# A change to a kernel

A Trainium2 kernel in Tile. Each change is traced through the code before it is run; then its result is given, and at the end why.

## The inputs

From the reference program:

~~~python
D_MODEL = 1024
BATCH = 1
SEQ = 256
DEPTH = 2
GRID_W = 64
ROPE_THETA = 500000.0
Q_BLOCK = 128
A_HEADS = 4
A_HEAD_DIM = 64
A_ROT = A_HEAD_DIM // 4
A_Q = A_HEADS * 2 * A_HEAD_DIM
A_K = A_HEADS * 2 * A_HEAD_DIM
A_V = A_HEADS * 2 * A_HEAD_DIM
B_HEADS = 8
B_NOPE = 64
B_ROPE = 32
B_V = 64
B_Q_RANK = 256
B_KV_RANK = 128
C_HEADS = 16
C_HEAD_DIM = 64
C_WIDTH = C_HEADS * C_HEAD_DIM
NA_ROWS = 8
NA_COLS = 16
N_GROUPS = 4
EXPERTS_PER_GROUP = 8
N_EXPERTS = N_GROUPS * EXPERTS_PER_GROUP
TOP_K = 2
D_EXPERT = 512
MOE_BLOCK = 128
DN_ALPHA = (2 * DEPTH) ** 0.25
DN_BETA = (8 * DEPTH) ** -0.25
LN_EPS = 1e-5
RMS_EPS = 1e-6
EVEN_IN = A_Q + A_K + A_V + B_Q_RANK + B_KV_RANK + B_ROPE
EVEN_SPLITS = (A_Q, A_Q + A_K, A_Q + A_K + A_V, A_Q + A_K + A_V + B_Q_RANK,
               A_Q + A_K + A_V + B_Q_RANK + B_KV_RANK)
EVEN_OUT = A_HEADS * 2 * A_HEAD_DIM + B_HEADS * B_V
N_EVEN = (DEPTH + 1) // 2
N_ODD = DEPTH // 2
DEPTH_2 = 1
D_MIX = D_MODEL
D_LRU = D_MIX // 2
def setup_inputs(seed=0):
    out = dict(first_inputs(seed))
    for name, value in second_inputs(seed + 1).items():
        if name != "x":
            out[name + "_2"] = value
    return out
def setup_inputs(seed=0):
    import zlib
    import numpy as np
    out = dict(_drawn_inputs(seed))
    spreads = {}
    factors = {'even_lam_k2': 3.211,
     'even_subln_g': 5.215,
     'even_q_norm_g': 8.0,
     'even_kv_norm_g': 8.0,
     'odd_rel_bias': 23.407,
     'b_router_group': 4.393,
     'b_router_expert': 6.351,
     'lru_gate_a_b_2': 31.081,
     'lru_gate_x_b_2': 8.0,
     'ret_norm_gain_2': 3.044,
     'ffn_conv_b_2': 4.514,
     'lru_norm_gain_2': 2.892,
     'norm2_gain_2': 3.235}
    for name, (base, spread) in spreads.items():
        noise = np.random.default_rng([zlib.crc32(name.encode()), seed]).standard_normal(out[name].shape)
        drawn = base * np.exp(spread * noise) if base else spread * noise
        out[name] = __import__('jax').numpy.asarray(drawn.astype(out[name].dtype))
    for name, factor in factors.items():
        out[name] = (out[name] * factor).astype(out[name].dtype)
    return out
~~~

## The kernel

This version passes the check below. Parts that the changes do not touch are left out, as marked.

~~~python
import math
from contextlib import ExitStack
import numpy as np
import concourse.bass as bass
import concourse.tile as tile
from concourse import mybir
from concourse.bass import ds
from concourse._compat import with_exitstack
F32 = mybir.dt.float32
F32R = mybir.dt.float32r
BF = mybir.dt.bfloat16
I32 = mybir.dt.int32
# ... lines 13 to 15 left out
ALPHA = 4.0 ** 0.25
LN_EPS = 1e-5
RMS_EPS = 1e-6
NSLOT = 9
# ... lines 20 to 27 left out
CA_W = _o
# ... lines 29 to 45 left out
def two_blocks(ctx, tc, I, out, dbg=None):
# ... lines 47 to 49 left out
    keep = ctx.enter_context(tc.tile_pool(name="keep", bufs=1))
    ringp = ctx.enter_context(tc.tile_pool(name="ring", bufs=NSLOT))
    tiny = ctx.enter_context(tc.tile_pool(name="tiny", bufs=2))
    ca = keep.tile([128, CA_W], F32, name="ca")
    rows = keep.tile([128, 256], F32, name="rows")
    res = keep.tile([128, 2, 1024], F32, name="res")
    thi = keep.tile([128, 8, 256], F32R, name="thi")
    tlo = keep.tile([128, 8, 256], F32R, name="tlo")
    def cav(n):
        o, w = CA[n]
        return ca[:, o:o + w]
    ident = cav("ident")
    nhalf = cav("nhalf")
    chunks = []
    def add_chunk(*loads):
        chunks.append(loads)
        return len(chunks) - 1
    def flat(n, i=None):
        a = I[n] if i is None else I[n][i]
# ... lines 69 to 80 stand in the diff
        for e in range(NE):
            for s in range(2):
                g = wg[l, e].rearrange("(p k) f -> p k f", k=8)[:, 4 * s:4 * s + 4, :]
                u = wu[l, e].rearrange("(p k) f -> p k f", k=8)[:, 4 * s:4 * s + 4, :]
                ix["gu", l, e, s] = add_chunk((slice(0, 2048), "p (k f) -> p k f", g),
                                              (slice(2048, 4096), "p (k f) -> p k f", u))
            d = wd[l, e].rearrange("(k p) d -> p k d", p=128)
            ix["dn", l, e] = add_chunk((slice(0, 4096), "p (k f) -> p k f", d))
    expert_chunks(0)
    for i in range(2):
        ix["odv", i] = flat("od_v", i)
    for i in range(5):
        ix["odq", i] = flat("od_qk", i)
    for i in range(2):
        ix["odo", i] = flat("od_o", i)
    expert_chunks(1)
    ix["cs"] = flat("cs")
    for i in (0, 2, 3, 4, 1, 5):
        ix["in2", i] = flat("in2", i)
    for i in range(2):
        ix["out2", i] = flat("out2", i)
    for i in range(6):
        ix["up", 2 * i] = flat("up", 2 * i)
        ix["down", i] = flat("down", i)
        ix["up", 2 * i + 1] = flat("up", 2 * i + 1)
    ring = {}
    state = {"next": 0, "hold": 0}
    def issue():
        k = state["next"]
        if k >= len(chunks):
            return
        state["next"] += 1
        t = ringp.tile([128, 4096], F32, tag="r", name=f"r{k}")
        for sl, pat, src in chunks[k]:
            d = t[:, sl]
            if pat:
                d = d.rearrange(pat, f=src.shape[2])
            nc.sync.dma_start(d, src)
        ring[k] = t
# ... lines 120 to 125 left out
    def scratch(name, dt=F32):
        return ringp.tile([128, 4096], dt, tag="r", name=name)
# ... lines 128 to 133 left out
    def view(t, o, shape):
        n = 1
        for s in shape:
            n *= s
        a = t[:, o:o + n]
        if len(shape) == 2:
            a = a.rearrange("p (a b) -> p a b", b=shape[1])
        elif len(shape) == 3:
            a = a.rearrange("p (a b c) -> p a b c", b=shape[1], c=shape[2])
        return a
    def dump(name, ap):
        if dbg is not None and name in dbg:
            nc.gpsimd.dma_start(dbg[name], ap)
    def mm3(o, ah, al, bh, bl, first, last):
        nc.tensor.matmul(o, ah, bh, start=first, stop=False)
        nc.tensor.matmul(o, ah, bl, start=False, stop=False)
        nc.tensor.matmul(o, al, bh, start=False, stop=last)
    def split(hi, lo, src):
        nc.scalar.activation(hi, src, AF.Copy)
        nc.vector.tensor_tensor(lo, src, hi.bitcast(F32), op=OP.subtract)
# ... lines 154 to 160 left out
    def bcast_row(ps_pool, name, dst):
        r = ROWS.index(name)
        for h in range(2):
            p = ps_pool.tile([128, 2, 256], F32, tag="b", name="bcp")
            for q in range(2):
                k = r * 4 + h * 2 + q
                nc.tensor.matmul(p[:, q, :], ident[:, k:k + 1].to_broadcast([128, 128]), rows,
                                 start=True, stop=True)
            nc.scalar.activation(dst[:, h * 512:(h + 1) * 512], p.rearrange("p a b -> p (a b)"), AF.Copy)
    def to_T(ps_pool, src, c):
        for g in range(2):
            p = ps_pool.tile([128, 4, 128], F32, tag="b", name="ttp")
            for k in range(4):
                kt = g * 4 + k
                nc.tensor.transpose(p[:, k, :], src[:, kt * 128:(kt + 1) * 128], ident)
            split(thi[:, g * 4:g * 4 + 4, c * 128:(c + 1) * 128],
                  tlo[:, g * 4:g * 4 + 4, c * 128:(c + 1) * 128], p)
    class Pieces:
        def __init__(self, pool, order, nb):
            self.pool, self.ready, self.todo, self.nb = pool, [], list(order), nb
            self.n = 0
            self.fill()
        def buf(self):
            if isinstance(self.pool, list):
                self.n += 1
                t = self.pool[self.n % len(self.pool)]
                return t[:, 0], t[:, 1]
            hi = self.pool.tile([128, 512], F32R, tag="whi", name="whi", bufs=self.nb)
            lo = self.pool.tile([128, 512], F32R, tag="wlo", name="wlo", bufs=self.nb)
            return hi, lo
        def fill(self):
            while self.todo and len(self.ready) < self.nb - 1:
                k, q, n, last = self.todo.pop(0)
                hi, lo = self.buf()
                split(hi[:, :n], lo[:, :n], ring[k][:, q:q + n])
                self.ready.append((hi[:, :n], lo[:, :n]))
                if last:
                    done(k)
        def next(self):
            r = self.ready.pop(0)
            self.fill()
# ... lines 202 to 218 stand in the diff
        for kt in range(8):
            hi, lo = P.next()
            for c in range(2):
                s = slice(c * 128, c * 128 + 128)
                mm3(outs[c], thi[:, kt, s], tlo[:, kt, s], hi, lo, kt == 0, kt == 7)
            if W:
                W.tick()
    def form2(P, o, W=None):
        for q in range(2):
            hi, lo = P.next()
            hv, lv = (a.rearrange("p (k f) -> p k f", k=4) for a in (hi, lo))
            for k in range(4):
                kt = 4 * q + k
# ... lines 232 to 253 stand in the diff
        nmu = tiny.tile([128, 2], F32, name="nmu")
        ss = tiny.tile([128, 2], F32, name="lnss")
        R = {}
        def add(c):
            for h in range(2):
                r = res[:, c, h * 512:(h + 1) * 512]
                v.scalar_tensor_tensor(r, r, scale, outs[c][h], op0=OP.mult, op1=OP.add, accum_out=sums[:, c, h:h + 1])
        def centre(c):
            v.tensor_scalar(nmu[:, c:c + 1], sums[:, c, 0:1], sums[:, c, 1:2], -1.0 / 1024, op0=OP.add, op1=OP.mult)
            nc.scalar.activation(junk, res[:, c, :], AF.Square, bias=nmu[:, c:c + 1], accum_out=ss[:, c:c + 1])
            v.scalar_tensor_tensor(u, res[:, c, :], nmu[:, c:c + 1], g, op0=OP.add, op1=OP.mult)
            R[c] = rstd_of(tiny, ss[:, c:c + 1], 1, 1.0 / 1024, LN_EPS, name="lnr")
        def fin(c):
            for h in range(2):
                f = slice(h * 512, h * 512 + 512)
                v.scalar_tensor_tensor(res[:, c, f], u[:, f], R[c], b[:, f], op0=OP.mult, op1=OP.add)
        add(0)
        centre(0)
        add(1)
        fin(0)
        centre(1)
        if then:
            then(0)
        fin(1)
        if then:
            then(1)
    xh = thi.rearrange("p a b -> p (a b)").rearrange("p (c k q) -> p c k q", c=2, k=8)
    xl = tlo.rearrange("p a b -> p (a b)").rearrange("p (c k q) -> p c k q", c=2, k=8)
    class Route:
        def __init__(self, l, bank, half):
            self.l, self.bank, self.half = l, bank, half
            t = lambda n, w, dt=F32: tiny.tile([128, 2, w], dt, name=n, bufs=1)
            self.L, self.E, self.A = t("rtL", 36), t("rtE", 32), t("rtA", 32, BF)
            self.gm, self.m1 = t("rtg", 1), t("rtm", 1)
        def logits(self, c):
            wr = cav("wr").rearrange("p (l k f) -> p l k f", l=2, k=8)[:, self.l]
            br = cav("br").rearrange("p (l f) -> p l f", l=2)[:, self.l]
# ... lines 291 to 305 left out
        def top(self, c):
            v = nc.vector
            t = lambda n, w: tiny.tile([128, w], F32, name=n)
            G, X = self.L[:, c, 0:4], self.L[:, c, 4:36]
            E, A = self.E[:, c], self.A[:, c]
            gm, m1 = self.gm[:, c], self.m1[:, c]
            v.tensor_tensor(self.L[:, c], self.o[c], self.br, op=OP.add)
            k4, km, pen = t("rt1", 4), t("rt2", 1), t("rt3", 4)
            v.tensor_reduce(gm, G, axis=AX.X, op=OP.max)
            v.scalar_tensor_tensor(k4, G, gm, cav("desc4"), op0=OP.is_equal, op1=OP.mult)
# ... lines 316 to 321 left out
            v.scalar_tensor_tensor(k, E, m1, cav("desc"), op0=OP.is_equal, op1=OP.mult)
# ... lines 323 to 326 left out
            v.scalar_tensor_tensor(k, k, m2, cav("desc"), op0=OP.is_equal, op1=OP.mult)
            v.tensor_reduce(km, k, axis=AX.X, op=OP.max)
            v.scalar_tensor_tensor(A, k, km, o1, op0=OP.is_equal, op1=OP.add)
        def gates(self):
# ... lines 331 to 335 left out
            for c in range(2):
                nc.scalar.activation(eg[:, c], self.L[:, c, 0:4], AF.Exp, bias=ng[:, c], accum_out=sg[:, c])
                nc.scalar.activation(W[:, c], self.E[:, c], AF.Exp, bias=nm[:, c])
            for c in range(2):
                v.tensor_tensor_reduce(out=W[:, c], in0=W[:, c], in1=self.A[:, c], scale=1.0, scalar=0.0,
                                       op0=OP.mult, op1=OP.add, accum_out=den[:, c])
            v.tensor_tensor(den, den, sg, op=OP.mult)
            v.reciprocal(den, den)
# ... lines 344 to 353 stand in the diff
        with ExitStack() as st:
            pool = st.enter_context(tc.tile_pool(name="ev", bufs=1))
            ps = st.enter_context(tc.tile_pool(name="evps", bufs=8, space=PSUM))
# ... lines 357 to 386 stand in the diff
            nc.vector.tensor_tensor(lp, lamv[:, 0:4:2, :], lamv[:, 1:4:2, :], op=OP.mult)
            ls = pool.tile([128, 2], F32, name="ls")
            nc.vector.tensor_reduce(ls, lp, axis=AX.X, op=OP.add)
            le = pool.tile([128, 2], F32, name="le")
            nc.scalar.activation(le, ls, AF.Exp)
            lam = pool.tile([128, 1], F32, name="lam")
            lam0 = 0.8 - 0.6 * math.exp(0.0)
            nc.vector.scalar_tensor_tensor(lam, le[:, 0:1], lam0, le[:, 1:2], op0=OP.add, op1=OP.subtract)
            def rope(dst, src, tab, nh, half, c):
                C = tab[:, c, 0, None, :].to_broadcast([128, nh, 2 * half])
                S = tab[:, c, 1, None, :].to_broadcast([128, nh, 2 * half])
                t = pool.tile([128, 2, nh * 2 * half], F32, tag=f"rope{half}", name="rope", bufs=2)
# ... lines 399 to 401 left out
                nc.vector.tensor_tensor(b, src, S, op=OP.mult)
                nc.vector.tensor_tensor(dst[:, :, 0:half], a[:, :, 0:half], b[:, :, half:], op=OP.add)
                nc.vector.tensor_tensor(dst[:, :, half:], a[:, :, half:], b[:, :, 0:half], op=OP.add)
            ta = cev("ropea").rearrange("p (c s d) -> p c s d", c=2, s=2)
            tb = cev("ropeb").rearrange("p (c s d) -> p c s d", c=2, s=2)
            def qk_evac(j, c, o):
                src = o.rearrange("p (h d) -> p h d", d=64)
                dst = qk_tok[:, j, c, :].rearrange("p (h d) -> p h d", d=64)
                nc.scalar.activation(dst[:, :, 16:], src[:, :, 16:], AF.Copy)
                rope(dst[:, :, 0:16], src[:, :, 0:16], ta, 8, 8, c)
            def qk_T(j, c):
                p = bank([4, 128], "qkp")
                for h in range(4):
                    nc.tensor.transpose(p[:, h, :], qk_tok[:, j, c, h * 128:(h + 1) * 128], ident)
                if c == 0:
                    nc.scalar.activation(qkT[:, j, :, c * 128:(c + 1) * 128], p, AF.Copy)
# ... lines 418 to 420 left out
            def d_scores(h):
                b = [bank([2, 256], f"sc{m}") for m in range(2)]
                for qc in range(2):
                    for m in range(2):
                        s = slice(m * 64, m * 64 + 64)
# ... lines 426 to 432 left out
            def d_soft(h):
                b, mx = SC.pop(h)
                e = ebuf[h % 2]
                s = pool.tile([128, 2, 2], F32, name="dsm", bufs=2)
                for m in range(2):
                    for qc in range(2):
                        nc.scalar.activation(e[:, m, qc, :], b[m][:, qc, :], AF.Exp, scale=0.125,
                                             bias=mx[:, m, qc:qc + 1], accum_out=s[:, m, qc:qc + 1])
                nc.vector.reciprocal(s, s)
                nc.vector.tensor_scalar(s[:, 1, :], s[:, 1, :], lam, None, op0=OP.mult)
                for qc in range(2):
                    nc.vector.tensor_scalar(e[:, 1, qc, :], e[:, 1, qc, :], s[:, 1, qc:qc + 1], None, op0=OP.mult)
                    nc.vector.scalar_tensor_tensor(e[:, 0, qc, :], e[:, 0, qc, :], s[:, 0, qc:qc + 1], e[:, 1, qc, :],
                                                   op0=OP.mult, op1=OP.subtract)
            WT = {}
            def d_T(h):
                e = ebuf[h % 2]
                p = bank([2, 256], "wT")
# ... lines 451 to 462 stand in the diff
                    for kc in range(2):
                        nc.tensor.matmul(od[qc][:, h, :], w[:, kc, qc * 128:(qc + 1) * 128],
                                         v_d[:, kc, h * 128:(h + 1) * 128], start=kc == 0, stop=kc == 1)
            lss = pool.tile([128, 2, 2], F32, name="lss")
            nc.vector.memset(cn[:, :, 384:448], 0.0)
            def l_norm(o):
                for c in range(2):
                    nc.scalar.activation(junk[:, 0:256], o[c][:, 0:256], AF.Square, scale=1.0 / 16, accum_out=lss[:, 0, c:c + 1])
                    nc.scalar.activation(junk[:, 0:128], o[c][:, 256:384], AF.Square, scale=128.0 ** -0.5, accum_out=lss[:, 1, c:c + 1])
                lr = rstd_of(pool, lss.rearrange("p a b -> p (a b)"), 4, 1.0, RMS_EPS, name="lrr")
                for c in range(2):
                    nc.vector.tensor_scalar(cn[:, c, 0:256], o[c][:, 0:256], lr[:, c:c + 1], None, op0=OP.mult)
                    nc.vector.tensor_scalar(cn[:, c, 256:384], o[c][:, 256:384], lr[:, 2 + c:3 + c], None, op0=OP.mult)
                    kr = cn[:, c, 448:480]
                    rope(kr[:, None, :], o[c][:, None, 384:416], tb, 1, 16, c)
                    nc.vector.tensor_copy(cn[:, c, 480:512], kr)
            def l_T(c):
                p = bank([4, 128], "cTp")
                for k in range(4):
                    nc.tensor.transpose(p[:, k, :], cn[:, c, k * 128:(k + 1) * 128], ident)
                s = slice(c * 128, c * 128 + 128)
                for k in range(2):
                    nc.scalar.activation(cT[:, k, s], p[:, k, :], AF.Copy, scale=cev("qn")[:, k:k + 1])
                nc.vector.tensor_scalar(cT[:, 2, s], p[:, 2, :], cev("kvn"), None, op0=OP.mult)
                nc.vector.tensor_copy(cT[:, 3, s], p[:, 3, :])
            def l_v(c):
                uv = ring[ix["lat"]][:, 2560:3072]
                p = bank([512], "lvp")
                nc.tensor.matmul(p, cT[:, 2, c * 128:(c + 1) * 128], uv, start=True, stop=True)
                nc.scalar.activation(v_l[:, c, :], p, AF.Copy)
            qtab = cev("qtab")[:, None, :].to_broadcast([128, 2, 256])
            def l_proj(g):
                lat = ring[ix["lat"]]
                uq, uk = view(lat, 0, [2, 8, 128]), view(lat, 2048, [8, 64])
                d = qkl[g % 2]
                nc.gpsimd.tensor_copy(d[64:128, 1], cT[64:128, 3:4, :].to_broadcast([64, 2, 256]))
                pq = bank([2, 256], "lqp")
                pk = bank([2, 256], "lkp")
                for i in range(2):
                    h = 2 * g + i
                    for k in range(2):
                        nc.tensor.matmul(pq[:, i, :], uq[:, k, h, :], cT[:, k, :], start=k == 0, stop=k == 1)
                    nc.tensor.matmul(pk[0:64, i, :], uk[:, h, :], cT[:, 2, :], start=True, stop=True)
                nc.vector.tensor_tensor(d[:, 0], pq, qtab, op=OP.mult)
                nc.scalar.activation(d[0:64, 1], pk[0:64], AF.Copy)
                if g == 3:
                    done(ix["lat"])
            def a_norm():
                dss = pool.tile([128, 8], F32, name="dss")
                for c in range(2):
                    for h in range(4):
                        nc.scalar.activation(junk[:, 0:128], od[c][:, h, :], AF.Square, accum_out=dss[:, c * 4 + h:c * 4 + h + 1])
                dr = rstd_of(pool, dss, 8, 1.0 / 128, RMS_EPS, post=1.0 - lam0, name="drr")
                for c in range(2):
                    nc.vector.tensor_tensor(a_tok[:, c, :].rearrange("p (h d) -> p h d", h=4), od[c],
                                            dr[:, c * 4:c * 4 + 4, None].to_broadcast([128, 4, 128]), op=OP.mult)
            def a_T(c):
                p = bank([4, 128], "aTp")
                for h in range(4):
                    nc.tensor.transpose(p[:, h, :], a_tok[:, c, h * 128:(h + 1) * 128], ident)
                hi, lo = (t[:, 0:4, c * 128:(c + 1) * 128] for t in (thi, tlo))
                nc.scalar.activation(hi, p, AF.Copy, scale=cev("subln"))
                g = cev("subln")
                for h in range(4):
                    nc.vector.scalar_tensor_tensor(lo[:, h, :], p[:, h, :], g, hi[:, h, :].bitcast(F32),
                                                   op0=OP.mult, op1=OP.subtract)
            LS = 96.0 ** -0.5
            lps = {}
            def l_scores(h):
                d = qkl[h // 2 % 2]
                b = bank([2, 256], "lsc")
                for qc in range(2):
                    nc.tensor.matmul(b[:, qc, :], d[:, 0, h % 2, qc * 128:(qc + 1) * 128], d[:, 1, h % 2, :], start=True, stop=True)
# ... lines 536 to 542 stand in the diff
                                         accum_out=s[:, qc:qc + 1])
                nc.vector.reciprocal(s, s)
# ... lines 545 to 551 stand in the diff
                        nc.tensor.transpose(p[:, kc, qc * 128:(qc + 1) * 128], e[:, qc, kc * 128:(kc + 1) * 128], ident)
                w = pool.tile([128, 2, 256], F32, tag="wTs", name="lpTs", bufs=2)
                if h % 2:
                    nc.scalar.activation(w, p, AF.Copy)
# ... lines 556 to 628 stand in the diff
                issue()
            dump("x1_0", res)
            return R
    R = even()
    if dbg is not None and "x1_0" in dbg:
        return
    def moe(l, R, gname, bname, keep_slots):
        with ExitStack() as st:
            pool = st.enter_context(tc.tile_pool(name=f"mo{l}", bufs=1))
            accp = st.enter_context(tc.tile_pool(name=f"acc{l}", bufs=1, space=PSUM))
            ps = st.enter_context(tc.tile_pool(name=f"mps{l}", bufs=2, space=PSUM))
            def bank(shape, name, tag="b", bufs=2):
                return ps.tile([128] + shape, F32, tag=tag, name=name, bufs=bufs)
            v = nc.vector
            A = R.A
            pp = bank([3, 32], "posp", "y", 1)
            ones = onesb.to_broadcast([128, 128])
            nc.tensor.matmul(pp[:, 0], trib, A[:, 0], start=True, stop=True)
            nc.tensor.matmul(pp[:, 1], ones, A[:, 0], start=True, stop=False)
            nc.tensor.matmul(pp[:, 1], trib, A[:, 1], start=False, stop=True)
            nc.tensor.matmul(pp[:, 2], ones, A[:, 0], start=True, stop=False)
            nc.tensor.matmul(pp[:, 2], ones, A[:, 1], start=False, stop=True)
# ... lines 651 to 658 left out
            def gates():
                W = R.gates()
# ... lines 661 to 666 left out
                nc.gpsimd.tensor_scalar(res, res, ALPHA, None, op0=OP.mult)
# ... lines 668 to 700 left out
            def gather(g, u, tag="b"):
# ... lines 702 to 705 left out
                for i in range(2):
                    kt = 2 * u + i
# ... lines 708 to 715 left out
            def gate_up(e):
# ... lines 717 to 719 left out
                for half in range(2):
                    t = ring[ix["gu", l, e, half]].rearrange("p (m k f) -> p m k f", m=2, k=4)
                    for k in range(4):
                        kt = half * 4 + k
# ... lines 724 to 740 left out
                v.tensor_scalar(t, p, cav("slot"), None, op0=OP.is_equal)
# ... lines 742 to 767 left out
            def overflow():
# ... lines 769 to 778 left out
                with tc.If(n > CAP):
                    for c in range(2):
# ... lines 781 to 787 left out
                        with tc.For_i(0, NE, 1) as e:
                            wg = I["w_gate"][l][ds(e, 1)].rearrange("o (p k) f -> (o p) k f", k=8)
                            wu = I["w_up"][l][ds(e, 1)].rearrange("o (p k) f -> (o p) k f", k=8)
                            wd = I["w_down"][l][ds(e, 1)].rearrange("o (k p) f -> (o p) k f", p=128)
                            v.tensor_copy(oc, over[:, c, ds(e, 1)])
                            for fh in range(2):
                                fs = slice(fh * 256, fh * 256 + 256)
# ... lines 795 to 816 left out
            gb = None
            for e in range(NE):
                if e == NE - 1 - (keep_slots - 1) // 3:
                    state["hold"] = keep_slots
                if e % 4 == 0 and e + 4 >= NE:
                    gb = pool.tile([128, 2, 1024], F32, tag="xg", name="gb", bufs=2)
# ... lines 823 to 846 left out
    def odd():
        with ExitStack() as st:
# ... lines 849 to 851 left out
            def bank(shape, name):
                return ps.tile([128] + shape, F32, tag="b", name=name)
# ... lines 854 to 856 left out
            ohi, olo = view(s2, 0, [8, 256]), view(s2, 2048, [8, 256])
# ... lines 858 to 861 left out
            P = Pieces(pool, order + whole(ix["odo", 0]) + whole(ix["odo", 1]), 5)
# ... lines 863 to 870 left out
            QK, S, PT, ops = {}, {}, {}, {}
# ... lines 872 to 883 left out
            def soft(h):
                b = S.pop(h)
                sb = pool.tile([128, 2, 4, 40], F32, name="ssb", bufs=2)
# ... lines 887 to 904 left out
            def pT(h):
# ... lines 906 to 912 left out
                nc.scalar.activation(w, p, AF.Copy)
                PT[h] = w
            def outp(h):
                w = PT.pop(h)
# ... lines 917 to 919 left out
                s = slice((h % 2) * 64, (h % 2) * 64 + 64)
                for kc in range(2):
                    nc.tensor.matmul(o[s], V[:, kc, h * 64:(h + 1) * 64], w[:, kc, :], start=kc == 0, stop=kc == 1)
                if h % 2 == 1:
                    i = h // 2
                    hi, lo = (t[:, i, :].rearrange("p (r c q) -> p c r q", r=4, c=2) for t in (ohi, olo))
                    split(hi, lo, o.rearrange("p (c r q) -> p c r q", c=2, r=4))
            for hf in range(2):
                o = [bank([512], "vp") for _ in range(2)]
                form1(P, o, W)
                for c in range(2):
                    nc.scalar.activation(V[:, c, hf * 512:(hf + 1) * 512], o[c], AF.Copy)
            L = lambda f, *a: (lambda: f(*a))
            for i in range(8):
                q = pool.tile([128, 2, 256], F32, name="qk", bufs=2)
                o = bank([256], "qp")
                form2(P, o, W)
                nc.scalar.activation(q[:, 0].rearrange("p (c r q) -> p c r q", c=2, r=4),
                                     o.rearrange("p (r c q) -> p c r q", r=4, c=2), AF.Copy, scale=0.125)
                o = bank([256], "kp")
                form2(P, o, W)
                v.tensor_copy(q[:, 1], o)
                QK[i] = q
                at = W.i + 2
                h = 2 * i
                W.add(at, L(scores, i))
                if i:
                    W.add(at, lambda h=h: (soft(h), outp(h - 2)), lambda h=h: (soft(h + 1), outp(h - 1)))
                else:
                    W.add(at, L(soft, 0), L(soft, 1))
# ... lines 950 to 961 stand in the diff
            R.top(1)
            for _ in range(2):
                issue()
            dump("x1_1", res)
            return R
    R = odd()
    if dbg is not None and "x1_1" in dbg:
        return
    moe(1, R, "ln2_g1", "ln2_b1", 6)
    if dbg is not None and "x2_1" in dbg:
        return
    def rms_T(pool, ps, gname, g, u, junk):
# ... lines 974 to 976 left out
        for c in range(2):
            nc.scalar.activation(junk, res[:, c, :], AF.Square, accum_out=ss[:, c:c + 1])
        r = rstd_of(pool, ss, 2, 1.0 / 1024, RMS_EPS, name="rmr")
        for c in range(2):
            nc.vector.scalar_tensor_tensor(u[:, c, :], res[:, c, :], r[:, c:c + 1], g, op0=OP.mult, op1=OP.mult)
            to_T(ps, u[:, c, :], c)
    def mixer2(pool):
        with ExitStack() as st:
            ps = st.enter_context(tc.tile_pool(name="m2ps", bufs=8, space=PSUM))
            v = nc.vector
            def bank(shape, name):
                return ps.tile([128] + shape, F32, tag="b", name=name)
            s = [scratch(f"m{i}") for i in range(4)]
# ... lines 990 to 993 left out
            xpad = view(s[0], 0, [4, 259])
            xc = view(s[0], 1036, [4, 256])
            gl = view(s[0], 2060, [4, 256])
            ta, th, tx, av = (view(s[1], 1024 * i, [4, 256]) for i in range(4))
            qr, kr = (view(s[2], 1024 * i, [4, 256]) for i in range(2))
            vv = view(s[2], 2048, [2, 512])
# ... lines 1000 to 1003 left out
            P = Pieces(wb2, [x for i in (0, 2, 3, 4, 1, 5) for x in whole(ix["in2", i])]
# ... lines 1005 to 1038 left out
            L = lambda f, *a: (lambda: f(*a))
# ... lines 1040 to 1068 left out
            def lru_ss():
                o = bank([256], "ssb")
                ones = cav("ones").to_broadcast([128, 128])
# ... lines 1072 to 1130 left out
            for i in range(4):
                o = bank([256], "xl")
                form2(P, o, W)
                lru_conv(i, o)
                W.add(W.i + 3, L(lru_gate, i), L(lru_a, i))
            for n in range(8):
                o = bank([256], "qk")
                form2(P, o, W)
                raw[n] = pool.tile([128, 256], F32, name="raw", bufs=3)
                nc.scalar.activation(raw[n], o, AF.Copy)
                W.add(W.i + 1, L(rot, n))
                if n == 2:
                    W.add(W.i, L(lru_in, 0), L(lru_in, 1), lru_sqrt)
                if n >= 5:
                    W.add(W.i + 1, L(scores, n - 5))
            W.add(W.i + 2, L(scores, 3))
            for i in range(4):
                W.add(W.i, L(lru_scan, i))
            o = [bank([512], "vp") for _ in range(2)]
            form1(P, o, W)
            for c in range(2):
                nc.scalar.activation(vv[:, c, :], o[c], AF.Copy)
            for h in range(4):
                W.add(W.i + 1, L(ret_out, h))
            W.add(W.i, L(ret_norm, 0), L(ret_norm, 1), L(ret_scale, 0), L(ret_scale, 1))
            for i in range(4):
                o = bank([256], "gl")
                form2(P, o, W)
                nc.scalar.activation(gl[:, i, :], o, AF.Gelu_apprx_tanh)
                W.add(W.i + 1, L(lru_z, i))
            W.add(W.i + 2, lru_ss)
            o = [bank([512], "gp") for _ in range(2)]
            form1(P, o, W)
            W.flush()
            for i in range(4):
                split(thi[:, i, :], tlo[:, i, :], th[:, i, :])
            for c in range(2):
                nc.scalar.activation(gs[:, c, :], o[c], AF.Silu)
# ... lines 1169 to 1179 stand in the diff
                    v.tensor_tensor(r, r, wo[c][h], op=OP.add)
            dump("h2", res)
            rms_T(pool, ps, None, g, u, junk)
            for _ in range(4):
                issue()
    def ffn(pool):
        with ExitStack() as st:
# ... lines 1187 to 1195 left out
            for p in range(25):
                if p < 24:
                    order += whole(ix["up", p // 2])[4 * (p % 2):4 * (p % 2) + 4]
                if p:
                    i = (p - 1) % 4
                    order += whole(ix["down", (p - 1) // 4])[2 * i:2 * i + 2]
            P = Pieces(wb2, order, 7)
            M = {}
            def up(p):
                t = []
                for j in range(2):
                    o = ps.tile([128, 256], F32, tag="b", name="up")
                    form2(P, o)
# ... lines 1209 to 1212 left out
                    t.append(a)
                nc.scalar.activation(t[0], t[0], AF.Gelu_apprx_tanh)
                v.tensor_tensor(t[0], t[0], t[1], op=OP.mult)
                hi = pool.tile([128, 256], F32R, name="mhi", bufs=2)
                lo = pool.tile([128, 256], F32R, name="mlo", bufs=2)
                split(hi, lo, t[0])
                M[p] = (hi, lo)
            def dn(p):
                hi, lo = M.pop(p)
# ... lines 1222 to 1253 left out
def layout(v):
# ... lines 1255 to 1300 left out
    for i in range(2):
        start = np.clip(i * 32 + (p % 32)[:, None] - 8, 0, 48)
        kc = i * 24 + np.arange(40)[None, :]
# ... lines 1304 to 1322 left out
    R = np.zeros((128, 256), f)
# ... lines 1324 to 1367 left out
def kernel(**inputs):
# ... lines 1369 to 1372 left out
    I = {k: nc.dram_tensor(k, a.shape, mybir.dt.from_np(a.dtype), kind="ExternalInput").ap() for k, a in arrays.items()}
# ... lines 1374 to 1378 left out
~~~

## The check

Each version is built for the chip and then run in the instruction-level simulator with its race detector on. The run must end, and the outputs must be finite and agree with the reference within bounds. A version can fail by a data race, a semaphore race, a deadlock, NaN or inf, wrong values, a read of memory that it has not written, or a refusal by the build. The simulator fills memory that was never written with NaN and refuses most reads of bytes that still belong to an earlier tile. Tile gives a tile its slot at its first write; tiles of one tag take their slots in the order in which the code first writes them, while other ready work may be reordered; a deadlock over slots is found when the kernel is built.

## Change 1, to the kernel above

~~~diff
--- before.py
+++ after.py
@@ -69,12 +69,11 @@
         w = a.shape[1]
         return add_chunk((slice(0, w), None, a))
     ix = {}
+    ix["ev", 3] = add_chunk(*((slice(832 * i, 832 * i + 832), None, I["ev_in4"][:, 832 * i:832 * i + 832]) for i in range(4)))
+    ix["lat"] = flat("ev_lat")
     for i in range(3):
-        if i == 2:
-            ix["ev", 3] = flat("ev_in4")
         ix["ev", i] = flat("ev_in", i)
-    ix["lat"] = flat("ev_lat")
-    for i in range(2):
+    for i in (1, 0):
         ix["evo", i] = flat("ev_o", i)
     def expert_chunks(l):
         wg, wu, wd = I["w_gate"], I["w_up"], I["w_down"]
@@ -202,17 +201,19 @@
             return r
     class Weave:
         def __init__(self):
-            self.i, self.q = 0, []
-        def add(self, at, *fns):
+            self.i, self.q = 0, {}
+        def add(self, at, *fns, q=0):
             for f in fns:
-                self.q.append((at, f))
+                self.q.setdefault(q, []).append((at, f))
         def tick(self):
             self.i += 1
-            if self.q and self.q[0][0] <= self.i:
-                self.q.pop(0)[1]()
+            for q in self.q.values():
+                if q and q[0][0] <= self.i:
+                    q.pop(0)[1]()
         def flush(self):
-            while self.q:
-                self.q.pop(0)[1]()
+            for q in self.q.values():
+                while q:
+                    q.pop(0)[1]()
     def whole(k, n=512):
         return [(k, q * n, n, q == 7) for q in range(8)]
     def form1(P, outs, W=None):
@@ -232,22 +233,24 @@
                 mm3(o, hv[:, k], lv[:, k], thi[:, kt], tlo[:, kt], kt == 0, kt == 7)
             if W:
                 W.tick()
-    def form_out(P, outs, half, ah, al, W=None):
-        def mm(c, kt, h, w):
+    def form_out(P, outs, rows, first, last, W=None):
+        def mm(c, k, h, w):
             s = slice(c * 128, c * 128 + 128)
-            mm3(outs[c][h], ah[:, kt, s], al[:, kt, s], *w, kt == 0, kt == 7)
-        for kt in range(4 * half, 4 * half + 4 - 2 * half):
+            mm3(outs[c][h], rows[k][0][:, s], rows[k][1][:, s], *w, first and k == 0, last and k == 3)
+        for k in range(2 if last else 4):
             for h in range(2):
                 w = P.next()
                 for c in range(2):
-                    mm(c, kt, h, w)
+                    mm(c, k, h, w)
                 if W:
                     W.tick()
-        if half:
+        if last:
             w = [P.next() for _ in range(4)]
             for c in range(2):
                 for i in range(4):
-                    mm(c, 6 + i // 2, i % 2, w[i])
+                    mm(c, 2 + i // 2, i % 2, w[i])
+    def rows_of(hi, lo, half):
+        return [(hi[:, k], lo[:, k]) for k in range(4 * half, 4 * half + 4)]
     def add_norm(outs, scale, u, g, b, junk, then=None):
         v = nc.vector
         sums = tiny.tile([128, 2, 2], F32, name="sums")
@@ -344,10 +347,9 @@
             for c in range(2):
                 v.tensor_scalar(W[:, c], W[:, c], den[:, c], None, op0=OP.mult)
             return W
-    nc.sync.dma_start(res[:, 0, :], I["x"][0:128, :])
-    nc.sync.dma_start(res[:, 1, :], I["x"][128:256, :])
-    nc.scalar.dma_start(ca, I["ca"])
-    nc.scalar.dma_start(rows, I["rows"])
+    nc.sync.dma_start(ident, I["ca"][:, 0:128])
+    for c in range(2):
+        nc.sync.dma_start(res[:, c, :], I["x"][c * 128:(c + 1) * 128, :])
     trib = keep.tile([128, 128], BF, name="trib")
     onesb = keep.tile([128, 1], BF, name="onesb")
     def even():
@@ -357,30 +359,33 @@
             def bank(shape, name):
                 return ps.tile([128] + shape, F32, tag="b", name=name)
             ce = pool.tile([128, CE_W], F32, name="ce")
-            nc.scalar.dma_start(ce, I["ce"])
             def cev(n):
                 o, w = CE[n]
                 return ce[:, o:o + w]
-            sa = scratch("sa")
-            sb = scratch("sb")
-            for _ in range(NSLOT - 2):
+            sa, sb, sc = scratch("sa"), scratch("sb"), scratch("sc")
+            so = scratch("so", F32R)
+            issue()
+            nc.sync.dma_start(ce, I["ce"])
+            nc.sync.dma_start(ca[:, 128:], I["ca"][:, 128:])
+            for _ in range(NSLOT - 5):
                 issue()
+            nc.sync.dma_start(rows, I["rows"])
             qk_tok = view(sa, 0, [2, 2, 512])
+            ebuf = [view(sa, 1024 * i, [2, 2, 256]) for i in range(2)]
             qkT = view(sa, 2048, [2, 4, 256])
-            cT = view(sa, 0, [4, 256])
-            v_l = view(sa, 1024, [2, 512])
-            qkl = [view(sa, 2048 + 1024 * i, [2, 2, 256]) for i in range(2)]
-            v_d = view(sb, 0, [2, 512])
-            a_tok = v_d
-            cn = view(sb, 1024, [2, 512])
-            ebuf = [view(sb, 2048 + 1024 * i, [2, 2, 256]) for i in range(2)]
+            v_d = a_tok = view(sb, 0, [2, 512])
+            v_l = view(sb, 1024, [2, 512])
+            cn = view(sb, 2048, [2, 512])
+            elat = [view(sb, 2048 + 512 * i, [2, 256]) for i in range(4)]
+            cT = view(sc, 0, [4, 256])
+            qkl = [view(sc, 1024 + 1024 * i, [2, 2, 256]) for i in range(2)]
+            lhi, llo = view(so, 0, [4, 256]), view(so, 1024, [4, 256])
+            wd = [view(sc, 3072 + 512 * i, [2, 256]) for i in range(2)]
             junk = pool.tile([128, 256], F32, name="junk")
             for c in range(2):
                 to_T(ps, res[:, c, :], c)
-            nc.vector.tensor_copy(trib, cav("tri"))
-            nc.vector.tensor_copy(onesb, cav("ones"))
-            P = Pieces(pool, whole(ix["ev", 0]) + whole(ix["ev", 1]) + whole(ix["ev", 3], 416) + whole(ix["ev", 2])
-                       + whole(ix["evo", 0]) + whole(ix["evo", 1]), 5)
+            P = Pieces(pool, whole(ix["ev", 3], 416) + whole(ix["ev", 0]) + whole(ix["ev", 1]) + whole(ix["ev", 2])
+                       + whole(ix["evo", 1]) + whole(ix["evo", 0]), 5)
             W = Weave()
             lamv = cev("lam").rearrange("p (a b) -> p a b", b=64)
             lp = junk[:, 0:128].rearrange("p (a b) -> p a b", b=64)
@@ -451,12 +456,10 @@
                 for qc in range(2):
                     for kc in range(2):
                         nc.tensor.transpose(p[:, kc, qc * 128:(qc + 1) * 128], e[:, 0, qc, kc * 128:(kc + 1) * 128], ident)
-                w = pool.tile([128, 2, 256], F32, name="wTs", bufs=2)
-                nc.scalar.activation(w, p, AF.Copy)
-                WT[h] = w
+                nc.scalar.activation(wd[h % 2], p, AF.Copy)
             od = []
             def d_out(h):
-                w = WT.pop(h)
+                w = wd[h % 2]
                 if not od:
                     od.extend(bank([4, 128], f"od{c}") for c in range(2))
                 for qc in range(2):
@@ -536,7 +539,7 @@
                 mx = pool.tile([128, 2], F32, name="lmx", bufs=2)
                 nc.vector.tensor_reduce(mx, b, axis=AX.X, op=OP.max)
                 nc.vector.tensor_scalar(mx, mx, -LS, None, op0=OP.mult)
-                e = ebuf[h % 2][:, h // 2 % 2]
+                e = elat[h % 4]
                 s = pool.tile([128, 2], F32, name="lsm", bufs=2)
                 for qc in range(2):
                     nc.scalar.activation(e[:, qc, :], b[:, qc, :], AF.Exp, scale=LS, bias=mx[:, qc:qc + 1],
@@ -545,7 +548,7 @@
                 for qc in range(2):
                     nc.vector.tensor_scalar(e[:, qc, :], e[:, qc, :], s[:, qc:qc + 1], None, op0=OP.mult)
             def l_pT(h):
-                e = ebuf[h % 2][:, h // 2 % 2]
+                e = elat[h % 4]
                 p = bank([2, 256], "lpT")
                 for qc in range(2):
                     for kc in range(2):
@@ -556,73 +559,51 @@
                 else:
                     nc.vector.tensor_copy(w, p)
                 WT[h] = w
-            def l_out(h):
-                w = WT.pop(h)
-                if h % 2 == 0:
-                    lps[h // 2] = bank([256], "lop")
-                o = lps[h // 2]
-                s = slice((h % 2) * 64, (h % 2) * 64 + 64)
+            def l_out(g):
+                o = bank([256], "lop")
+                w = [WT.pop(2 * g + i) for i in range(2)]
                 for kc in range(2):
-                    nc.tensor.matmul(o[s], v_l[:, kc, h * 64:(h + 1) * 64], w[:, kc, :], start=kc == 0, stop=kc == 1)
-                if h % 2 == 1:
-                    split(thi[:, 4 + h // 2, :], tlo[:, 4 + h // 2, :], o)
+                    for i in range(2):
+                        h = 2 * g + i
+                        nc.tensor.matmul(o[i * 64:i * 64 + 64], v_l[:, kc, h * 64:(h + 1) * 64], w[i][:, kc, :],
+                                         start=kc == 0, stop=kc == 1)
+                split(lhi[:, g, :], llo[:, g, :], o)
             L = lambda f, *a: (lambda: f(*a))
+            B = lambda *fs: (lambda: [f() for f in fs])
+            o = [bank([416], "hl") for _ in range(2)]
+            form1(P, o, W)
+            nc.vector.tensor_copy(trib, cav("tri"))
+            nc.vector.tensor_copy(onesb, cav("ones"))
+            l_norm(o)
+            S, T, O, PR = (lambda h: L(l_scores, h)), (lambda h: L(l_pT, h)), (lambda g: L(l_out, g)), (lambda g: L(l_proj, g))
+            W.add(W.i + 3, B(L(l_T, 0), L(l_T, 1)))
+            W.add(W.i + 5, B(PR(0), L(l_v, 0)), B(S(0), L(l_v, 1)), S(1), PR(1), T(0), S(2), T(1), B(S(3), O(0)),
+                  PR(2), T(2), S(4), T(3), B(S(5), O(1)), PR(3), T(4), S(6), T(5), B(S(7), O(2)), T(6), T(7), O(3))
             for j in range(2):
                 o = [bank([512], "hq") for _ in range(2)]
                 form1(P, o, W)
                 for c in range(2):
                     qk_evac(j, c, o[c])
-                W.add(W.i + 3, L(qk_T, j, 0), L(qk_T, j, 1))
-            W.add(W.i + 4, L(d_scores, 0), L(d_soft, 0), L(d_scores, 1), L(d_soft, 1), L(d_T, 0))
-            o = [bank([416], "hl") for _ in range(2)]
-            form1(P, o, W)
-            l_norm(o)
-            W.add(W.i + 2, L(d_T, 1), L(d_scores, 2), L(d_soft, 2), L(d_scores, 3), L(l_T, 0), L(l_T, 1))
+                W.add(W.i + 3 - j, L(qk_T, j, 0), L(qk_T, j, 1), q=1)
+            D = lambda h: B(L(d_scores, h), L(d_soft, h))
+            W.add(W.i + 4, D(0), D(1), L(d_T, 0), D(2), L(d_T, 1), q=1)
             o = [bank([512], "hv") for _ in range(2)]
             form1(P, o, W)
             for c in range(2):
                 nc.scalar.activation(v_d[:, c, :], o[c], AF.Copy)
+            W.add(W.i + 1, D(3), L(d_out, 0), L(d_T, 2), L(d_out, 1), L(d_T, 3), L(d_out, 2), L(d_out, 3), a_norm, q=1)
+            W.add(0, B(L(a_T, 0), L(a_T, 1)), q=1)
+            mo = [[bank([512], "mo") for _ in range(2)] for _ in range(2)]
+            form_out(P, mo, rows_of(lhi, llo, 0), True, False, W)
             W.flush()
-            l_proj(0)
-            d_soft(3)
-            d_out(0)
-            d_out(1)
-            d_T(2)
-            for c in range(2):
-                l_v(c)
-            l_scores(0)
-            d_T(3)
-            d_out(2)
-            l_scores(1)
-            l_proj(1)
-            d_out(3)
-            a_norm()
-            l_pT(0)
-            l_scores(2)
-            l_out(0)
-            for c in range(2):
-                a_T(c)
-            gb = view(sb, 2048, [2, 1024])
-            mo = [[bank([512], "mo") for _ in range(2)] for _ in range(2)]
-            for h in range(1, 8):
-                W.add(0, L(l_pT, h))
-                if h == 1:
-                    W.add(0, L(l_proj, 2))
-                if h == 3:
-                    W.add(0, L(l_proj, 3))
-                if h + 2 < 8:
-                    W.add(0, L(l_scores, h + 2))
-                W.add(0, L(l_out, h))
-            for _ in range(4):
-                W.tick()
-            form_out(P, mo, 0, thi, tlo, W)
-            W.flush()
+            for _ in range(2):
+                issue()
+            gb = view(sa, 0, [2, 1024])
             bcast_row(ps, "ln1_g0", gb[:, 0, :])
             bcast_row(ps, "ln1_b0", gb[:, 1, :])
-            dump("catT", thi.bitcast(F32))
-            form_out(P, mo, 1, thi, tlo)
+            form_out(P, mo, rows_of(thi, tlo, 0), False, True)
             R = Route(0, bank, lambda: pool.tile([128, 2, 256], F32, tag="wTs", name="xT", bufs=2))
-            add_norm(mo, ALPHA, sa[:, 0:1024], gb[:, 0, :], gb[:, 1, :], sa[:, 1024:2048], R.logits)
+            add_norm(mo, ALPHA, sa[:, 2048:3072], gb[:, 0, :], gb[:, 1, :], sa[:, 3072:4096], R.logits)
             R.top(0)
             R.top(1)
             for _ in range(2):
@@ -950,12 +931,12 @@
                 W.add(at, lambda h=h: (pT(h), pT(h + 1)))
             mo = [[bank([512], "mo") for _ in range(2)] for _ in range(2)]
             W.add(0, L(outp, 14), L(outp, 15))
-            form_out(P, mo, 0, ohi, olo, W)
+            form_out(P, mo, rows_of(ohi, olo, 0), True, False, W)
             W.flush()
             gb = view(s1, 2048, [2, 1024])
             bcast_row(ps, "ln1_g1", gb[:, 0, :])
             bcast_row(ps, "ln1_b1", gb[:, 1, :])
-            form_out(P, mo, 1, ohi, olo)
+            form_out(P, mo, rows_of(ohi, olo, 1), False, True)
             R = Route(1, bank, lambda: pool.tile([128, 2, 256], F32, tag="pTs", name="xT", bufs=2))
             add_norm(mo, ALPHA, s1[:, 0:1024], gb[:, 0, :], gb[:, 1, :], s1[:, 1024:2048], R.logits)
             R.top(0)
@@ -1169,11 +1150,11 @@
                 W.add(W.i + 2, L(ret_gate, c))
             W.add(W.i + 2, L(ret_T, 0), L(ret_T, 1))
             wo = [[bank([512], "wo") for _ in range(2)] for _ in range(2)]
-            form_out(P, wo, 0, thi, tlo, W)
+            form_out(P, wo, rows_of(thi, tlo, 0), True, False, W)
             W.flush()
             bcast_row(ps, "n2", g)
             bcast_row(ps, "fin", fing)
-            form_out(P, wo, 1, thi, tlo)
+            form_out(P, wo, rows_of(thi, tlo, 1), False, True)
             for c in range(2):
                 for h in range(2):
                     r = res[:, c, h * 512:(h + 1) * 512]
~~~

### Trace

1. The hunks in the diff's order.
 (a) Chunk order becomes ev3 (four column loads of 832), lat, ev0, ev1, ev2, evo1, evo0.
 (b) `Weave` keeps a dict of queues. One entry per queue is popped per tick.
 (c) `form_out` takes a list of four rows plus first/last flags, and `rows_of` is new.
 (d) `ident`, `x`, the rest of `ca`, `ce` and `rows` now load on sync, in a new order.
 (e) `even` has four scratch tiles (sa, sb, sc, so) of tag "r" and new views in them. `trib`/`onesb` are filled later.
 (f) `d_T` writes `wd[h % 2]`. `l_scores` and `l_pT` use `elat[h % 4]`.
 (g) `l_out(g)` handles two heads in one PSUM bank and splits into `lhi`/`llo`.
 (h) The schedule uses two queues. The latent half of the output projection goes first, and two `issue()` calls are added.
 (i) odd and mixer2 call `form_out` with the new arguments.

2. Chunk widths. 4*832 = 3328 = 8*416, which matches `whole(ix["ev", 3], 416)`. The first `issue()` takes ev3 and `range(NSLOT - 5)` takes four more: lat, ev0, ev1, ev2. `Pieces` starts with ev3, which is in `ring`. With nb = 5, four pieces stand ready, so the last piece of the n-th chunk is split at next number 8n-4. That gives done(ev3) at next 4, ev0 at 12, ev1 at 20, ev2 at 28, evo1 at 36 and evo0 at 44. The body of `done` is left out. Taken as one issue per done, evo1 is issued at next 4 and evo0 at next 12, both long before their pieces are split.

3. Ticks. form1 on ev3 ends at W.i = 8. Queue 0 then runs:
 - 11: both l_T. 13: PR0 and l_v0. 14: S0 and l_v1. 15: S1. 16: PR1.
 - 17: T0. 18: S2. 19: T1. 20: S3 and O0. 21: PR2. 22: T2. 23: S4. 24: T3.
 - 25: S5 and O1. 26: PR3. 27: T4. 28: S6. 29: T5. 30: S7 and O2. 31: T6. 32: T7. 33: O3.

 Queue 1 runs:
 - 19 and 20: qk_T(0,·). 26 and 27: qk_T(1,·).
 - 28: D0. 29: D1. 30: dT0. 31: D2. 32: dT1.
 - 33: D3. 34: d_out0. 35: dT2. 36: d_out1. 37: dT3. 38: d_out2. 39: d_out3. 40: a_norm.
 - Both a_T come in the flush.

 The j = 1 add is made at W.i = 24 with `W.i + 3 - j` = 26, as used above.

4. Does the early `form_out` read `lhi` before `l_out` writes it? Its ticks are 33 to 40, two per row. Row 0 is read before tick 33, and O0 ran at 20. Rows 1 and 2 come from O1 at 25 and O2 at 30. Row 3 is first read after tick 38, and O3 ran at 33. The margin for row 3 is five ticks, so every row exists when read.

5. Views in sa. `qk_tok` and the two `ebuf` views both cover 0..2047. The first write of `ebuf` is D0 at 28; the last read of `qk_tok` is qk_T(1,1) at 27. D2 rewrites ebuf0 at 31 after dT0 at 30, and D3 rewrites ebuf1 at 33 after dT1 at 32. `qkT` at 2048..4095 is last read by D3. After the flush, `gb` takes 0..2047 and add_norm's u and junk take 2048..4095, where nothing is live.

6. Views in sb. v_d is 0..1023, v_l 1024..2047, cn 2048..3071, and elat four times 512 from 2048 to 4095. elat0 and elat1 overlie cn. cn is last read by l_T at 11, and S0 writes at 14. S4 (23), S5 (25), S6 (28) and S7 (30) follow T0 (17), T1 (19), T2 (22) and T3 (24). `a_tok = v_d` is written by a_norm at 40, after d_out3 at 39. v_d is evacuated after tick 32, before d_out0 at 34.

7. Views in sc and so. cT is 0..1023, qkl 1024..3071, wd 3072..4095. PR2 at 21 rewrites qkl0 after S1 at 15, and PR3 at 26 rewrites qkl1 after S3 at 20. wd0 is written at 30, read at 34, rewritten at 35, read at 38. wd1 is written at 32, read at 36, rewritten at 37, read at 39. lhi and llo are disjoint F32R halves of 1024, and matmul pairs them with F32R pieces. The l_pT tiles of tag "wTs" have two buffers: T0 and T1 are consumed by O0 at 20 before T2 at 22, and likewise up to O3 at 33.

8. Slots of tag "r", in order of first write:
 - 1 to 5: the five chunks. 6: sb (the cn memset). 7: evo1. 8: sc (tick 11). 9: evo0 (next 12). 10: sa (qk_evac after tick 16, needs ev3 free).
 - 11: the chunk at next 20. 12: so (O0 at tick 20). Could tile 12 wait for ever? Three releases are needed, and ev3, ev0 and ev1 are fully split by next 20.
 - 13: the issue from done(lat) in PR3 at tick 26; lat's last reads precede it. 14: from ev2 at next 28. 15: from evo1 at next 36.
 - 16 and 17: the two new issues. sb, sc and so are all dead once the flush is emitted, so three slots serve two tiles.
 - 18: from evo0. 19 and 20: the remaining dead slot, then sa after add_norm.

 No waiter depends on a later tile. The issue total is 5+7+2+2 = 16, and the old one was 7+7+2 = 16, so the experts find the same ring state.

9. PSUM. `l_out` keeps two groups open in one bank, one on partitions 0..63 and one on 64..127. Does the second start wipe the first group's bits? The Trainium skill's PSUM page says a start clears the bank only over the 32-partition quadrants written, and that groups in different quadrants are independent. Quadrants 0,1 and 2,3 are disjoint. Both contract over 128 partitions, so no second row tile appears.

10. Bank count, 8 of tag "b". Around ticks 33 and 34: mo takes four, od two, and O3, D3's pair and the dT banks rotate through the rest. Each rotating bank is evacuated inside its own callable, so later first writes wait only on earlier work. od first appears at tick 34 and is read at 40.

11. `form_out` indices. first with k = 0 starts and last with k = 3 stops. The non-last call covers rows 0..3 with eight pieces. The last call covers rows 0 and 1, then four held pieces for rows 2 and 3, when `todo` is empty and nothing refills their buffers. In even, evo1 pairs with the latent rows and evo0 with `thi[:, 0:4]`, the old pairing in another order. a_T overwrites thi only after all form1 calls are emitted. odd and mixer2 pass halves 0 and 1 with unchanged pairing.

12. `Weave` with one queue pops exactly as before. A callable that adds to queue 0 during the loop finds its key present, so the dict does not grow.

13. Loads. `ident` takes `I["ca"][:, 0:128]`, and `ca[:, 128:]` brings the rest. This needs ident at offset 0 of `CA`; that table is left out. A 128-wide identity fits the split. ce is loaded before lamv, rows before bcast_row, nhalf and tri before l_norm and trib. moe reads trib much later.

14. Nothing found fails. The riskiest new access is the read of `lhi` row 3 while queue 0 drains, closed by O3 at tick 33. The slot order closes at `so` with ev1's release. What remains open is the unseen offset of ident and the body of `done`. The forecast is a pass.

Verdict before the run: it passes the check (chance of passing: 88 in 100).

### Result

The version passed the check.

## Why change 1 passed

A near version deadlocked:

~~~text
DeadlockException: Deadlock detected!
Tile r11_1073 (needed by I-1074, InstDMACopy from kernel.py::117) is waiting for a slot of tag 'r' of pool 'ring' (bufs=9); all of that tag's slots are held by r10_970, r5_193, r6_321, r7_501, r8_676, r9_712, sa_83, sb_84, so_86.
Tile lpTs_880 (needed by I-881, InstActivation from kernel.py::559) is waiting for a slot of tag 'wTs' of pool 'ev' (bufs=2); all of that tag's slots are held by lpTs_842, wTs_825.
If the tiles on a line above must be live at the same time, raise bufs= for their tag or give some of them another tag.
  line 1357, in kernel: with tile.TileContext(nc) as tc:
~~~

From that version to this one:

~~~diff
--- before.py
+++ after.py
@@ -381,4 +381,5 @@
             qkl = [view(sc, 1024 + 1024 * i, [2, 2, 256]) for i in range(2)]
             lhi, llo = view(so, 0, [4, 256]), view(so, 1024, [4, 256])
+            wd = [view(sc, 3072 + 512 * i, [2, 256]) for i in range(2)]
             junk = pool.tile([128, 256], F32, name="junk")
             for c in range(2):
@@ -456,10 +457,8 @@
                     for kc in range(2):
                         nc.tensor.transpose(p[:, kc, qc * 128:(qc + 1) * 128], e[:, 0, qc, kc * 128:(kc + 1) * 128], ident)
-                w = pool.tile([128, 2, 256], F32, name="wTs", bufs=2)
-                nc.scalar.activation(w, p, AF.Copy)
-                WT[h] = w
+                nc.scalar.activation(wd[h % 2], p, AF.Copy)
             od = []
             def d_out(h):
-                w = WT.pop(h)
+                w = wd[h % 2]
                 if not od:
                     od.extend(bank([4, 128], f"od{c}") for c in range(2))
~~~

The easiest place to break is the pair of interleaved queues sharing one two-slot tag. The rule comes from the check and the message: a tag's tiles get slots in code order of first write, and a tile waits until a slot is released.

In the near version `d_T` also took tag "wTs" (`bufs=2`). The code puts `d_T(0)` at tick 30, `l_pT(6)` at 31 and `l_pT(7)` at 32. The message shows the result: an `lpTs` tile waits while one `lpTs` and one `wTs` tile hold both slots, likely T7 behind T6 and `d_T(0)`.

T6 is released by `l_out(3)` at 33, which needs T7. `d_T(0)` is released by `d_out(0)` at 34, which the code puts after `l_out(3)`. What holds `d_out(0)` back is not in the message, which names only the slots. The order of tag "b" alone would not do it, since the first matmul into the `lop` bank reads only T6. The "ring" line likely follows from the same stall, which keeps sa, sb and so live.

Here `nc.scalar.activation(wd[h % 2], p, AF.Copy)` writes sc columns 3072 to 4095. The "wTs" tag then serves only `l_pT` during the weave, and each pair is consumed by its own `l_out(g)` before the next pair is written. `wd` itself is safe: `d_out(0)` at 34 precedes `d_T(2)` at 35, and `d_out(1)` at 36 precedes `d_T(3)` at 37.

On a chip. No chip run of this version is shown, and a pass in the simulator leaves that open.

The trace in hindsight. Step 7 decided it: "wTs" carries pairs consumed by each `l_out`, and `wd` is read at 34 and 36 before its rewrites at 35 and 37. Step 10 adds that the banks wait only on earlier work. Step 14 ranked the `lhi` read as riskiest, without weighing a tag shared between the queues.

The ticks, the next counts 4 to 44 and the 16 issues recount correctly. Step 4 is loose on row 0: its second half is read after tick 33 and before tick 34, which leaves the conclusion as it is. Step 2 assumed one issue per `done`, step 13 assumed `ident` at offset 0, and step 11's empty `todo` rests for mixer2 on a left-out piece list and buffer count. The pass shows that none of these broke this run.

To carry over. When callables from two interleaved queues take tiles of one tag, merge their first writes by tick and check that no tile waits for a slot whose release needs a later tile; count the PSUM banks in the same way.
